# Router logits on TensorE: tokens as the stationary operand, with the split partial sums, their SBUF copy and the merging matmul removed

A Trainium2 kernel in raw Bass, reviewed for correctness before it was run.

## The reference

~~~python
import jax, jax.numpy as jnp
from jax import lax
import numpy as np
D_MODEL = 1024
BATCH = 1
SEQ = 256
DEPTH = 1
CONV_WIDTH = 512
CONV_KERNEL = 3
N_HEADS = 8
HEAD_DIM = 64
ATTN_WIDTH = N_HEADS * HEAD_DIM
MOBA_BLOCK = 256
MOBA_TOPK = 3
QUERY_CHUNK = 32
N_GROUPS = 4
EXPERTS_PER_GROUP = 8
N_EXPERTS = N_GROUPS * EXPERTS_PER_GROUP
EXPERT_TOPK = 2
D_EXPERT = 256
LN_EPS = 1e-5
IN_COLS = 3 * CONV_WIDTH + 3 * ATTN_WIDTH + 2 * D_MODEL
SPLITS = [CONV_WIDTH, 2 * CONV_WIDTH, 3 * CONV_WIDTH,
          3 * CONV_WIDTH + ATTN_WIDTH, 3 * CONV_WIDTH + 2 * ATTN_WIDTH,
          3 * CONV_WIDTH + 3 * ATTN_WIDTH, 3 * CONV_WIDTH + 3 * ATTN_WIDTH + D_MODEL]
kernel_name = 'hybrid_conv_moba_hmoe'
def layer_norm(x, g, b):
    xf = x.astype(jnp.float32)
    mu = jnp.mean(xf, axis=-1, keepdims=True)
    var = jnp.mean(jnp.square(xf - mu), axis=-1, keepdims=True)
    return ((xf - mu) * lax.rsqrt(var + LN_EPS) * g + b).astype(x.dtype)
def causal_depthwise_conv(u, w):
    return lax.conv_general_dilated(
        u, w[:, None, :].astype(u.dtype), window_strides=(1,),
        padding=[(CONV_KERNEL - 1, 0)], dimension_numbers=('NWC', 'WIO', 'NWC'),
        feature_group_count=u.shape[-1])
def alibi_slopes():
    return jnp.asarray(2.0 ** (-8.0 * np.arange(1, N_HEADS + 1) / N_HEADS), jnp.float32)
def moba_attention(q, k, v, slopes):
    nb_, h_, s_, hd = q.shape
    s_pad = -(-s_ // MOBA_BLOCK) * MOBA_BLOCK
    pad = ((0, 0), (0, 0), (0, s_pad - s_), (0, 0))
    nblk = s_pad // MOBA_BLOCK
    kb = jnp.pad(k, pad).reshape(nb_, h_, nblk, MOBA_BLOCK, hd)
    vb = jnp.pad(v, pad).reshape(nb_, h_, nblk, MOBA_BLOCK, hd)
    kmean = jnp.mean(kb, axis=3)
    topk = min(MOBA_TOPK, nblk)
    n_chunks = s_ // QUERY_CHUNK
    qc = q.reshape(nb_, h_, n_chunks, QUERY_CHUNK, hd).transpose(2, 0, 1, 3, 4)
    scale = HEAD_DIM ** -0.5
    bidx = jnp.arange(nb_)[:, None, None, None]
    hidx = jnp.arange(h_)[None, :, None, None]
    offs = jnp.arange(MOBA_BLOCK)
    blk_ids = jnp.arange(nblk)
    def chunk_step(args):
        ci, qi = args
        t = ci * QUERY_CHUNK + jnp.arange(QUERY_CHUNK)
        own = (ci * QUERY_CHUNK) // MOBA_BLOCK
        gate = jnp.einsum('bhqd,bhnd->bhqn', qi, kmean).astype(jnp.float32)
        gate = jnp.where(blk_ids < own, gate, -jnp.inf)
        _, sel = lax.top_k(gate, topk)
        sel_valid = sel < own
        k_sel = kb[bidx, hidx, sel]
        v_sel = vb[bidx, hidx, sel]
        pos_past = sel[..., None] * MOBA_BLOCK + offs
        s_past = jnp.einsum('bhqd,bhqnkd->bhqnk', qi, k_sel).astype(jnp.float32) * scale
        s_past = s_past - slopes[:, None, None, None] * (t[:, None, None] - pos_past)
        s_past = jnp.where(sel_valid[..., None], s_past, -jnp.inf)
        k_own = lax.dynamic_slice_in_dim(kb, own, 1, axis=2)[:, :, 0]
        v_own = lax.dynamic_slice_in_dim(vb, own, 1, axis=2)[:, :, 0]
        pos_own = own * MOBA_BLOCK + offs
        s_own = jnp.einsum('bhqd,bhkd->bhqk', qi, k_own).astype(jnp.float32) * scale
        s_own = s_own - slopes[:, None, None] * (t[:, None] - pos_own)
        s_own = jnp.where(pos_own <= t[:, None], s_own, -jnp.inf)
        scores = jnp.concatenate(
            [s_past.reshape(nb_, h_, QUERY_CHUNK, topk * MOBA_BLOCK), s_own], axis=-1)
        p = jax.nn.softmax(scores, axis=-1).astype(v.dtype)
        p_past = p[..., :topk * MOBA_BLOCK].reshape(nb_, h_, QUERY_CHUNK, topk, MOBA_BLOCK)
        p_own = p[..., topk * MOBA_BLOCK:]
        return (jnp.einsum('bhqnk,bhqnkd->bhqd', p_past, v_sel)
                + jnp.einsum('bhqk,bhkd->bhqd', p_own, v_own))
    out = lax.map(chunk_step, (jnp.arange(n_chunks), qc))
    return out.transpose(1, 2, 0, 3, 4).reshape(nb_, h_, s_, hd)
def hybrid_mixer(x, w_in, conv_w, w_out_conv, w_out_attn, w_o, slopes):
    nb_, s_, _ = x.shape
    proj = jnp.einsum('bsd,dc->bsc', x, w_in)
    c_b, c_c, c_x, q, k, v, g_a, g_b = jnp.split(proj, SPLITS, axis=-1)
    y_conv = jnp.einsum('bsc,cd->bsd', c_b * causal_depthwise_conv(c_c * c_x, conv_w), w_out_conv)
    heads = lambda z: z.reshape(nb_, s_, N_HEADS, HEAD_DIM).transpose(0, 2, 1, 3)
    o = moba_attention(heads(q), heads(k), heads(v), slopes)
    o = o.transpose(0, 2, 1, 3).reshape(nb_, s_, ATTN_WIDTH)
    y_attn = jnp.einsum('bsc,cd->bsd', o, w_out_attn)
    y = jax.nn.sigmoid(g_a) * y_conv + jax.nn.sigmoid(g_b) * y_attn
    return jnp.einsum('bsd,de->bse', y, w_o)
def hierarchical_moe(x, w_router_group, w_router_expert, w_gate, w_up, w_down):
    nb_, s_, d_ = x.shape
    xt = x.reshape(-1, d_)
    g_prob = jax.nn.softmax((xt @ w_router_group).astype(jnp.float32), axis=-1)
    g_top_p, g_top = lax.top_k(g_prob, 1)
    e_logits = (xt @ w_router_expert).astype(jnp.float32).reshape(-1, N_GROUPS, EXPERTS_PER_GROUP)
    e_in_group = jnp.take_along_axis(e_logits, g_top[:, :, None], axis=1)[:, 0]
    e_top_logit, e_top = lax.top_k(e_in_group, EXPERT_TOPK)
    gate = g_top_p * jax.nn.softmax(e_top_logit, axis=-1)
    expert_id = g_top * EXPERTS_PER_GROUP + e_top
    combine = jnp.sum(jax.nn.one_hot(expert_id, N_EXPERTS, dtype=jnp.float32)
                      * gate[..., None], axis=1)
    h = (jax.nn.silu(jnp.einsum('td,edf->tef', xt, w_gate))
         * jnp.einsum('td,edf->tef', xt, w_up)
         * combine[..., None].astype(x.dtype))
    return jnp.einsum('tef,efd->td', h, w_down).reshape(nb_, s_, d_)
def setup_inputs(seed: int = 0) -> dict:
    key = jax.random.key(seed)
    ks = jax.random.split(key, 16)
    beta = (8.0 * DEPTH) ** -0.25
    nrm = lambda k, shape, sc: jax.random.normal(k, shape, jnp.float32) * sc
    ones = lambda n: jnp.ones((n,), jnp.float32)
    col_scale = jnp.concatenate([
        ones(CONV_WIDTH), ones(CONV_WIDTH), beta * ones(CONV_WIDTH),
        ones(ATTN_WIDTH), ones(ATTN_WIDTH), beta * ones(ATTN_WIDTH), ones(2 * D_MODEL)])
    return {
        'x': nrm(ks[0], (BATCH, SEQ, D_MODEL), 1.0),
        'w_in': nrm(ks[1], (DEPTH, D_MODEL, IN_COLS), D_MODEL ** -0.5) * col_scale,
        'conv_w': nrm(ks[2], (DEPTH, CONV_KERNEL, CONV_WIDTH), CONV_KERNEL ** -0.5),
        'w_out_conv': nrm(ks[3], (DEPTH, CONV_WIDTH, D_MODEL), beta * CONV_WIDTH ** -0.5),
        'w_out_attn': nrm(ks[4], (DEPTH, ATTN_WIDTH, D_MODEL), beta * ATTN_WIDTH ** -0.5),
        'w_o': nrm(ks[5], (DEPTH, D_MODEL, D_MODEL), beta * D_MODEL ** -0.5),
        'ln1_g': 1.0 + nrm(ks[6], (DEPTH, D_MODEL), 0.02),
        'ln1_b': nrm(ks[7], (DEPTH, D_MODEL), 0.02),
        'w_router_group': nrm(ks[8], (DEPTH, D_MODEL, N_GROUPS), D_MODEL ** -0.5),
        'w_router_expert': nrm(ks[9], (DEPTH, D_MODEL, N_EXPERTS), D_MODEL ** -0.5),
        'w_gate': nrm(ks[10], (DEPTH, N_EXPERTS, D_MODEL, D_EXPERT), beta * D_MODEL ** -0.5),
        'w_up': nrm(ks[11], (DEPTH, N_EXPERTS, D_MODEL, D_EXPERT), beta * D_MODEL ** -0.5),
        'w_down': nrm(ks[12], (DEPTH, N_EXPERTS, D_EXPERT, D_MODEL), beta * D_EXPERT ** -0.5),
        'ln2_g': 1.0 + nrm(ks[13], (DEPTH, D_MODEL), 0.02),
        'ln2_b': nrm(ks[14], (DEPTH, D_MODEL), 0.02),
    }
def reference(x, w_in, conv_w, w_out_conv, w_out_attn, w_o, ln1_g, ln1_b,
              w_router_group, w_router_expert, w_gate, w_up, w_down, ln2_g, ln2_b):
    alpha = (2.0 * DEPTH) ** 0.25
    slopes = alibi_slopes()
    for l in range(DEPTH):
        mix = hybrid_mixer(x, w_in[l], conv_w[l], w_out_conv[l], w_out_attn[l], w_o[l], slopes)
        x = layer_norm(alpha * x + mix, ln1_g[l], ln1_b[l])
        ffn = hierarchical_moe(x, w_router_group[l], w_router_expert[l], w_gate[l], w_up[l], w_down[l])
        x = layer_norm(alpha * x + ffn, ln2_g[l], ln2_b[l])
    return x
_drawn_inputs = setup_inputs
def setup_inputs(seed=0):
    import zlib
    import numpy as np
    out = dict(_drawn_inputs(seed))
    spreads = {}
    factors = {'ln1_b': 2.755, 'ln2_g': 7.51, 'ln2_b': 7.873, 'ln1_g': 2.675}
    for name, (base, spread) in spreads.items():
        noise = np.random.default_rng([zlib.crc32(name.encode()), seed]).standard_normal(out[name].shape)
        drawn = base * np.exp(spread * noise) if base else spread * noise
        out[name] = __import__('jax').numpy.asarray(drawn.astype(out[name].dtype))
    for name, factor in factors.items():
        out[name] = (out[name] * factor).astype(out[name].dtype)
    return out
~~~

## The kernel before

This version passed the check below.

Parts that the change does not touch are left out, as marked.

~~~python
import numpy as np
import concourse.bass as bass
from concourse import mybir
from contextlib import ExitStack
F32 = mybir.dt.float32
F32R = mybir.dt.float32r
BF16 = mybir.dt.bfloat16
I32 = mybir.dt.int32
ALU = mybir.AluOpType
ACT = mybir.ActivationFunctionType
AX = mybir.AxisListType
P = 128
SEQ, DM = 256, 1024
TT = SEQ // P
KC = DM // P
CW, AW = 512, 512
CC = CW // P
NH, HD = 8, 64
NG, EPG, DE = 4, 8, 256
NE = NG * EPG
FC = DE // P
QE = 4
NQ = NE // QE
SLOTS = P // QE
NL = NG + NE
EPS = 1e-5
ALPHA = 2.0 ** 0.25
SCALE = HD ** -0.5
MASKED = -1e30
MAX_ROUNDS = NQ + TT * SEQ // SLOTS
N_CONSTS = 11
N_SMALL = 16 * 7
FAR = 1000000
COL_B, COL_C, COL_X, COL_Q, COL_K, COL_V = (CW * i for i in range(6))
COL_GA = 3 * CW + 3 * AW
COL_GB = COL_GA + DM
GRP = 2 * P
NRAW, NSPL = 2, 4
HALF = 512
X1_PARTS = TT
Y_PIECES = ((4, 0, HALF), (5, HALF, HALF + HALF // 2), (6, HALF + HALF // 2, DM))
NY = len(Y_PIECES)
WARM_X, WARM_UNIT, WARM_NORM = 4, 4, 4
WARM_ROUND = 4, 3
WARM_LAST = 2, 4, 6
WARM_ROUTE = 9
KHALF = KC // 2
KPARTS = ((0, 1), (1, 2), (2, KHALF), (KHALF, 6), (6, KC))
XG_BANK = 4, 7, 5, 4, 7
GATE_PARTS = ((0, 2), (2, KHALF), (KHALF, KC))
NK = len(KPARTS)
def hybrid_block(nc, x, w_in, conv_w, w_out_conv, w_out_attn, w_o, ln1_g, ln1_b,
# ... lines 53 to 68 left out
    with ctx:
        def sb(name, shape, dt=F32, where=ctx):
            return where.enter_context(nc.sbuf_tensor(name, shape, dt))
        def sem(name):
            return ctx.enter_context(nc.semaphore(name))
# ... lines 74 to 100 left out
        gu0 = sb("gu0", [P, QE, 2, KC, DE])
        dn_scope = ExitStack()
        qT = sb("qT", [P, CC, SEQ], where=dn_scope)
        kT = sb("kT", [P, CC, SEQ], where=dn_scope)
# ... lines 105 to 117 left out
        convw = sb("convw", [P, CC, 3], where=dn_scope)
        dn_scope.close()
        dn = sb("dn", [P, QE, FC, DM])
        zx_scope = ExitStack()
        zx = sb("zx", [P, TT, DM], where=zx_scope)
        zx_scope.close()
        x1T_scope = ExitStack()
        sb("x1T_gap", [P, 5 * KC * DE], where=x1T_scope)
        x1T = sb("x1T", [P, KC, SEQ], where=x1T_scope)
        x1T_scope.close()
        mix_scope = ExitStack()
        xh = sb("xh", [P, KC, SEQ], F32R, mix_scope)
        xl = sb("xl", [P, KC, SEQ], F32R, mix_scope)
# ... lines 131 to 133 left out
        wl = sb("wl", [P, NSPL, KC * P], F32R, mix_scope)
        mix_scope.close()
        gu1 = sb("gu1", [P, QE, 2, KC, DE])
        z_scope = ExitStack()
        zh = sb("zh", [P, CC, SEQ], F32R, z_scope)
        zl = sb("zl", [P, CC, SEQ], F32R, z_scope)
        z_scope.close()
        dn_z_scope = ExitStack()
        dn_z = sb("dn_z", [P, FC, DM], where=dn_z_scope)
        dn_z_scope.close()
        lng = sb("lng", [P, DM])
        lnb = sb("lnb", [P, DM])
        o_scope = ExitStack()
        oh = sb("oh", [P, CC, SEQ], F32R, o_scope)
        ol = sb("ol", [P, CC, SEQ], F32R, o_scope)
        o_scope.close()
        dn_o_scope = ExitStack()
        dn_o = sb("dn_o", [P, FC, DM], where=dn_o_scope)
        dn_o_scope.close()
        ln_row = sb("ln_row", [P, 2, DM])
        y_scope = ExitStack()
        yh = sb("yh", [P, 2, SEQ], F32R, y_scope)
        yl = sb("yl", [P, 2, SEQ], F32R, y_scope)
        y_scope.close()
        lT_scope = ExitStack()
        lT = sb("lT", [P, TT, P], where=lT_scope)
        lT_scope.close()
        xg_scope = ExitStack()
        xg = sb("xg", [P, KC, P], where=xg_scope)
        xg_scope.close()
        tab_scope = ExitStack()
        sb("tab_gap", [P, KHALF * P], where=tab_scope)
        rounds_f = sb("rounds_f", [P, 4, 16], where=tab_scope)
        passed = sb("passed", [P, MAX_ROUNDS + 1, NQ], where=tab_scope)
        chosen = sb("chosen", [P, TT, NE], BF16, tab_scope)
        quad_f = sb("quad_f", [P, MAX_ROUNDS + 1], where=tab_scope)
        rounds_i = sb("rounds_i", [P, 1, 16], I32, tab_scope)
        tab_scope.close()
        h_scope = ExitStack()
        hs = sb("hs", [P, DE], where=h_scope)
        sb("h_gap", [P, DM - DE - FC * P], where=h_scope)
        hT = sb("hT", [P, FC, P], where=h_scope)
        h_scope.close()
        ys = sb("ys", [P, DM])
        comb_scope = ExitStack()
        hot = sb("hot", [P, TT, 2, NE], BF16, comb_scope)
        part = sb("part", [P, TT, NE], where=comb_scope)
        share = sb("share", [P, 2, TT, NG + 1], where=comb_scope)
        comb_scope.close()
        sg_scope = ExitStack()
        sg = sb("sg", [P, DE], where=sg_scope)
        sg_scope.close()
        yt1_scope = ExitStack()
        yt1 = sb("yt1", [P, SEQ], where=yt1_scope)
        yt1_scope.close()
        put = sb("put", [P, SEQ])
        raw1_scope = ExitStack()
        raw1 = sb("raw1", [P, KC * GRP], where=raw1_scope)
        raw1_scope.close()
        x1p = sb("x1p", [P, TT, KC, P])
        sig_scope = ExitStack()
        sig = sb("sig", [P, 2, 2 * SEQ], where=sig_scope)
        sig_scope.close()
        offs_scope = ExitStack()
        offs = sb("offs", [P, TT, NL], where=offs_scope)
        sb("offs_gap", [P, DM - TT * NL], where=offs_scope)
        route_scope = ExitStack()
        wr_scope = ExitStack()
        wr = sb("wr", [P, KC, 2 * NL], where=wr_scope)
        rsum_b = sb("rsum_b", [P, 2 * NL], where=wr_scope)
        wr_scope.close()
        rt_scope = ExitStack()
        rt = sb("rt", [P, 4, TT, NL], where=rt_scope)
        top = sb("top", [P, TT, 8], where=rt_scope)
        top_id = sb("top_id", [P, TT, 8], mybir.dt.uint32, rt_scope)
        sb("rt_gap", [P, 336], where=rt_scope)
        before = sb("before", [P, P], BF16, route_scope)
        ones_b = sb("ones_b", [P, P], BF16, route_scope)
        zeros_b = sb("zeros_b", [P, P], BF16, route_scope)
        expert_id = sb("expert_id", [P, NE], mybir.dt.uint32, route_scope)
        group_key = sb("group_key", [P, NG], where=route_scope)
        neg_mean = sb("neg_mean", [P, TT], where=route_scope)
        both = sb("both", [P, NL], where=route_scope)
        sb("route_gap", [P, 88], where=route_scope)
        round_id = sb("round_id", [P, MAX_ROUNDS + 1], where=route_scope)
        route_scope.close()
        rt_scope.close()
        offs_scope.close()
        dn_r = sb("dn_r", [P, FC, DM])
        bank = [ctx.enter_context(nc.psum_tensor(f"bank{i}", [P, HALF], F32)) for i in range(8)]
        gu = [gu0, gu1]
        raw = [raw0, raw1]
        yt = [yt0, yt1]
        dn_early = [dn_z, dn_o, dn_x, dn_r]
        NE_EARLY = len(dn_early)
        result = gu0[:, 0, 0, :, :].rearrange("p k c -> p (k c)").rearrange("p (t d) -> p t d", t=TT)
        spare = gu0[:, 0, 1, :, :].rearrange("p k c -> p (k c)")
        scaled, less_scaled, centred = (spare[:, i * HALF:(i + 1) * HALF] for i in range(3))
        by_rstd, by_mean = (gu0[:, 1, i, 0, 0:TT * P].rearrange("p (t s) -> p t s", t=TT) for i in range(2))
# ... lines 233 to 279 left out
        yh_done = sem("yh_done")
        yl_done = sem("yl_done")
        dve_link = sem("dve_link")
        nmax_done = sem("nmax_done")
        moment_done = sem("moment_done")
        rstd_done = sem("rstd_done")
        z_sb = [sem(f"z_sb{t}") for t in range(TT)]
        neg_mean_done = sem("neg_mean_done")
        x1p_done = sem("x1p_done")
        acc_done = sem("acc_done")
        wrb_done = sem("wrb_done")
        bias_ps = sem("bias_ps")
        bias_read = sem("bias_read")
        x1_done = sem("x1_done")
        x1T_ps = sem("x1T_ps")
        parts_ps = sem("parts_ps")
        lT_done = sem("lT_done")
        logit_ps = sem("logit_ps")
        gexp_in = sem("gexp_in")
        gexp_done = sem("gexp_done")
        routed = sem("routed")
        chosen_done = sem("chosen_done")
        offs_read = sem("offs_read")
        rank_ps = sem("rank_ps")
        rank_read = sem("rank_read")
        rounds_done = sem("rounds_done")
        quads_done = sem("quads_done")
        y_link = sem("y_link")
        rstd2_done = sem("rstd2_done")
        scaled_done = sem("scaled_done")
        centred_done = sem("centred_done")
        diag_done = sem("diag_done")
# ... lines 312 to 329 left out
        added = sem("added")
        phase_a = ([("q", 0), ("q", 1), ("k", 0), ("k", 1), ("v", 0), ("v", 1)]
                   + [(n, c) for c in range(CC // 2) for n in ("cc", "cx", "cb")])
        lead = [("ga", 0), ("gb", 0), ("ca", 0)]
        NA = len(phase_a)
        PB = NA + len(lead)
        JP = KC // 2
        START = {"q": COL_Q, "k": COL_K, "v": COL_V, "cc": COL_C, "cx": COL_X, "cb": COL_B,
                 "ga": COL_GA, "gb": COL_GB}
        sequence = (phase_a + lead
                    + [x for j in range(JP - 1) for x in (("ga", j + 1), ("gb", j + 1), ("ca", j + 1), ("wo", j))]
                    + [("wo", JP - 1)])
        UNITS = 2 * len(sequence)
        U0 = 2 * PB
        UPJ = 8
        APART_AT = P // 2
        AHEAD = NSPL - 2
        UA = 12
        LAST_PROBS = UA + 3 * CC
        assert UPJ % NSPL == 0 and UNITS == U0 + UPJ * (JP - 1) + 2
        def unit(n):
            return sequence[n // 2][0], 2 * sequence[n // 2][1] + n % 2
        def evacuated(n):
            mine = ("q", "k", "v", "cc")
            on_act = unit(n)[0] in mine
            return on_act, sum((unit(m)[0] in mine) == on_act for m in range(n + 1))
        block = ctx.enter_context(nc.Block())
        @block.sync
        def _(sp):
            def load_pair(slot, kind, idx, first=False):
                s = raw_in[slot]
# ... lines 361 to 430 left out
                        load_dn_early(2)
            n = len(sequence) - 1
            sp.wait_ge(lo_done, 2 * (n - NRAW + 1))
            load_pair(n % NRAW, *sequence[n])
            sp.wait_ge(unit_done, UNITS - 6)
            load_gu(1, 1, [0], parts=[1])
            sp.wait_ge(lo_done, UNITS - 2)
            load_gu(1, 1, [1], parts=[0])
            sp.wait_ge(unit_done, UNITS - 4)
            load_dn_early(0)
            load_dn_early(1)
            sp.wait_ge(unit_done, UNITS - 2)
            load_gu(1, 1, [2, 3], parts=[0])
            sp.wait_ge(acc_done, 2 * TT)
            load_gu(1, 1, [3], parts=[1])
            sp.wait_ge(parts_ps, TT)
            load_gu(1, 1, [2], parts=[1])
            sp.wait_ge(offs_read, TT)
            load_dn_early(3, slice(0, 1))
            sp.wait_ge(x1p_done, TT)
            load_gu(1, 1, [0], parts=[0])
            sp.wait_ge(rank_ps, 1)
            sp.wait_ge(gexp_in, 1)
            load_dn_early(3, slice(1, FC))
            def through(q):
                return sp.value_load(bounds[0:1, bass.ds(q, 1)], min_val=1, max_val=MAX_ROUNDS)
            sp.wait_ge(rounds_done, 1)
            over = through(1)
            for i, (lo, hi) in enumerate(GATE_PARTS):
                ks = slice(lo, hi)
                sp.wait_ge(gate_ps[i], over)
# ... lines 462 to 493 left out
        def _(pool):
            linked = [0]
            def link(ins):
                linked[0] += 1
                ins.then_inc(pool_link, 1)
                pool.wait_ge(pool_link, linked[0])
            def const(ins):
                ins.then_inc(consts, 1)
            link(pool.memset(ident[:, :], 0.0))
            pool.affine_select(out=ident[:, :], in_=ident[:, :], compare_op=ALU.not_equal, fill=1.0,
                               base=0, pattern=[[-1, P]], channel_multiplier=1).then_inc(ident_done, 1)
            link(pool.iota(dist[:, 0, :], pattern=[[1, P]], base=0, channel_multiplier=-1,
                           allow_small_or_imprecise_dtypes=True))
            link(pool.affine_select(out=dist[:, 0, :], in_=dist[:, 0, :], compare_op=ALU.is_ge,
                                    fill=MASKED, base=0, pattern=[[-1, P]], channel_multiplier=1))
# ... lines 509 to 526 left out
            for dst, src in ((convw[:, :, 0], convw_v[:, :, 0]), (convw[:, :, 1], convw_v[:, :, 1]),
                             (convw[:, :, 2], convw_v[:, :, 2]), (gcol[:, :], gcol_v), (bcol[:, :], bcol_v),
                             (wrg[:, :, :], wrg_v), (wre[:, :, :], wre_v)):
                pool.dma_start(dst, src, allow_slow_non_contiguous=True).then_inc(small_in, 16)
            pool.wait_ge(consts, N_CONSTS)
            for t in range(TT):
# ... lines 533 to 543 left out
            for t in range(TT):
                into = x1n[:, t, :].rearrange("q (p k) -> q k p", k=KC)
                link(pool.tensor_tensor(into, x1p[:, t, :, :], by_chunk[0], ALU.mult))
                pool.tensor_tensor(into, into, by_chunk[1], ALU.add).then_inc(x1_done, 1)
            pool.wait_ge(x1_done, X1_PARTS)
            for i, v in enumerate((ln2_g, ln2_b)):
# ... lines 550 to 558 left out
        def _(act):
# ... lines 560 to 604 left out
            for n in range(2):
                for h in range(2):
                    act.wait_ge(first_in[h], 16)
                    ks = slice(h * KC // 2, (h + 1) * KC // 2)
                    ins = act.activation(wh[:, n, :].rearrange("p (k c) -> p k c", k=KC)[:, ks, :],
                                         raw0[:, :].rearrange("p (k c) -> p k c", k=KC)
                                         [:, ks, n * P:(n + 1) * P], ACT.Copy)
                    ins.then_inc(hi_done if h else first_hi, 1)
            for n in range(U0):
                kind, c = unit(n)
# ... lines 615 to 703 left out
            for t in range(TT):
                act.wait_ge(rstd2_done, t + 1)
                act.activation(by_rstd[:, t, :], ident[:, :], ACT.Copy, scale=rstd[:, t:t + 1]).then_inc(diag_done, 1)
                if t == 0:
                    act.wait_ge(diag_done, 1)
# ... lines 709 to 716 left out
        def _(dve):
            linked = [0]
            def link(ins):
                linked[0] += 1
                ins.then_inc(dve_link, 1)
                dve.wait_ge(dve_link, linked[0])
            def low(n, j=None):
# ... lines 724 to 730 left out
            def attention(i):
                c = i // 3
                if i % 3 == 0 and c < CC:
                    for j in range(2):
# ... lines 735 to 737 left out
                        dve.scalar_tensor_tensor(
                            sc[:, j, :, :], dist[:, :, :], float(2.0 ** (-8.0 * (2 * c + j + 1) / NH)),
                            bank[j][:, 0:3 * P].rearrange("p (b k) -> p b k", b=3),
                            ALU.mult, ALU.add).then_inc(score_sb, 1)
                    for j in range(2):
                        dve.wait_ge(score_sb, 2 * c + j + 1)
                        dve.tensor_reduce(nmax[:, j, 0:1], sc[:, j, 0, :], AX.X, ALU.max, negate=True)
                        dve.tensor_reduce(nmax[:, j, 1:2], sc[:, j, 1:3, :], AX.XY, ALU.max,
                                          negate=True).then_inc(nmax_done, 1)
                if i % 3 == 1 and c < CC:
                    dve.wait_ge(exp_done, 2 * c + 2)
# ... lines 749 to 766 left out
            for n in range(2):
                for h in range(2):
                    dve.wait_ge(hi_done if h else first_hi, n + 1)
                    ks = slice(h * KC // 2, (h + 1) * KC // 2)
                    ins = dve.tensor_tensor(wl[:, n, :].rearrange("p (k c) -> p k c", k=KC)[:, ks, :],
                                            raw0[:, :].rearrange("p (k c) -> p k c", k=KC)
                                            [:, ks, n * P:(n + 1) * P],
                                            wh[:, n, :].bitcast(F32).rearrange("p (k c) -> p k c", k=KC)[:, ks, :],
                                            ALU.subtract)
                    ins.then_inc(lo_done if h else first_lo, 1)
            for n in range(2, NSPL):
                low(n)
            def scale_router():
                dve.wait_ge(consts, N_CONSTS)
                dve.wait_ge(small_in, N_SMALL)
                dve.tensor_tensor(both[:, :], ident[:, 0:NL], ident[:, APART_AT:APART_AT + NL], ALU.add)
                for v, cols in ((wrg, slice(0, NG)), (wre, slice(NG, NL))):
                    for w, o in ((gcol, 0), (bcol, NL)):
                        ins = dve.tensor_tensor(wr[:, :, o + cols.start:o + cols.stop], v[:, :, :],
                                                w[:, :].unsqueeze(2).to_broadcast([P, KC, cols.stop - cols.start]),
                                                ALU.mult)
                link(ins)
                dve.tensor_reduce(rsum_b[:, :], wr[:, :, :].rearrange("p k c -> p c k"), AX.X,
                                  ALU.add).then_inc(wrb_done, 1)
            for n in range(U0):
                kind, c = unit(n)
                src = bank[4 + n % 2][:, 0:SEQ]
                u, cv = u_t[:, c % 2, :], cv_t[:, c % 2, :]
                if n == 8:
                    scale_router()
                if UA <= n < U0 - 2 and kind != "cb":
# ... lines 798 to 809 left out
                if kind == "cx":
                    dve.wait_ge(evac_v, evacuated(n)[1])
                    link(dve.tensor_scalar(cv, u[:, 2:], convw[:, c, 2:3], None, ALU.mult))
                    link(dve.scalar_tensor_tensor(cv, u[:, 1:1 + SEQ], convw[:, c, 1:2], cv,
                                                  ALU.mult, ALU.add))
                    link(dve.scalar_tensor_tensor(cv, u[:, 0:SEQ], convw[:, c, 0:1], cv,
                                                  ALU.mult, ALU.add))
                if n + NSPL < U0 + AHEAD:
                    low(n + NSPL)
# ... lines 819 to 823 left out
            def y_chunk(j, m, done):
# ... lines 825 to 829 left out
                dve.tensor_tensor(yt[m][:, :], sig[:, m, 0:SEQ], sig[:, m, SEQ:2 * SEQ],
                                  ALU.add).then_inc(y_done, 1)
            def y_low(j, m):
                dve.wait_ge(yh_done, 2 * j + m + 1)
# ... lines 834 to 837 left out
            def add_x(t, h):
                dve.wait_ge(unit_done, U0 + UPJ)
                dve.scalar_tensor_tensor(bank[2 * t + h][:, :], x1[:, t, h * HALF:(h + 1) * HALF], ALPHA,
                                         bank[2 * t + h][:, :], ALU.mult, ALU.add).then_inc(seeded, 1)
            for j in range(JP - 1):
                for i in range(UPJ):
# ... lines 844 to 852 left out
            def variance(t):
                link(dve.bn_aggr(moments[:, t, :], stats[:, t, :, :]))
                dve.tensor_scalar(moments[:, t, 1:2], moments[:, t, 1:2], EPS, None,
                                  ALU.add).then_inc(moment_done, 1)
            dve.wait_ge(bias_ps, 1)
            dve.tensor_copy(rsum_b[:, :], bank[4][:, 0:2 * NL]).then_inc(bias_read, 1)
            for t in range(TT):
                dve.wait_ge(z_sb[t], 1)
                dve.bn_stats(stats[:, t, 0, :], zx[:, t, 0:HALF])
                dve.wait_ge(z_sb[t], 2)
                link(dve.bn_stats(stats[:, t, 1, :], zx[:, t, HALF:DM]))
                variance(t)
            dve.memset(rounds_f[:, :, :], 0.0)
            dve.wait_ge(rstd_done, 2)
            dve.scalar_tensor_tensor(neg_mean[:, :], moments[:, :, 0], -1.0, rstd[:, :],
                                     ALU.mult, ALU.mult).then_inc(neg_mean_done, 1)
            def take_parts(t):
                dve.wait_ge(parts_ps, t + 1)
                dve.tensor_copy(lT[:, t, :], bank[4 + t][:, 0:P]).then_inc(lT_done, 1)
            take_parts(0)
            dve.wait_ge(neg_mean_done, 1)
            dve.wait_ge(bias_read, 1)
            for t in range(TT):
                ins = dve.scalar_tensor_tensor(offs[:, t, :], rsum_b[:, 0:NL], neg_mean[:, t:t + 1],
                                               rsum_b[:, NL:2 * NL], ALU.mult, ALU.add)
            take_parts(1)
            link(ins)
            def over(v, n):
                return v.unsqueeze(2).to_broadcast([P, TT, n])
            def first_max(v, key, n, top, eq, hot, scratch, op=ALU.is_equal):
                link(dve.tensor_reduce(top, v, AX.X, ALU.max))
                for t in range(TT):
                    ins = dve.scalar_tensor_tensor(eq[:, t, :], v[:, t, :], top[:, t:t + 1], key,
                                                   ALU.is_ge, ALU.mult)
                link(ins)
                link(dve.tensor_reduce(scratch, eq, AX.X, ALU.max))
                link(dve.tensor_tensor(hot, eq, over(scratch, n), op))
            logit = rt[:, 0, :, :]
            gl, el = logit[:, :, 0:NG], logit[:, :, NG:NL]
            masked = rt[:, 1, :, 0:NE]
            hot1, hot2, top1, top2 = hot[:, :, 0, :], hot[:, :, 1, :], top[:, :, 0], top[:, :, 1]
            geq, gother = (rt[:, i, 0, 0:TT * NG].rearrange("p (t g) -> p t g", g=NG) for i in (2, 3))
            gtop, tmp, gsum, w1, w2 = (rs[:, i, :] for i in range(5))
            dve.wait_ge(logit_ps, 1)
            for t in range(TT):
                ins = dve.scalar_tensor_tensor(logit[:, t, :], bank[4][:, t * NL:(t + 1) * NL],
                                               rstd[:, t:t + 1], offs[:, t, :], ALU.mult, ALU.add
                                               ).then_inc(offs_read, 1)
            dve.wait_ge(offs_read, TT)
            first_max(gl, group_key[:, :], NG, gtop, geq, gother, tmp, ALU.not_equal)
            link(dve.scalar_tensor_tensor(masked.rearrange("p t (g e) -> p t g e", g=NG),
                                          gother.unsqueeze(3).to_broadcast([P, TT, NG, EPG]), MASKED,
                                          el.rearrange("p t (g e) -> p t g e", g=NG), ALU.mult, ALU.add))
            for t in range(TT):
                ins = dve.max(top[:, t, :], masked[:, t, :])
            link(ins)
            for t in range(TT):
                ins = dve.max_index(top_id[:, t, :], top[:, t, :], masked[:, t, :])
            link(ins)
            dve.tensor_tensor(hot[:, :, :, :], expert_id[:, :].unsqueeze(1).unsqueeze(1).to_broadcast(
                [P, TT, 2, NE]), top_id[:, :, 0:2].unsqueeze(3).to_broadcast([P, TT, 2, NE]),
                ALU.is_equal).then_inc(routed, 1)
            dve.wait_ge(routed, 1)
            dve.tensor_tensor(chosen[:, :, :], hot1, hot2, ALU.add).then_inc(chosen_done, 1)
            dve.tensor_tensor(e_in[:, :, 0:NG], gl, over(gtop, NG), ALU.subtract)
            dve.tensor_tensor(e_in[:, :, NG], top2, top1, ALU.subtract).then_inc(gexp_in, 1)
            dve.wait_ge(chosen_done, 1)
            dve.wait_ge(rank_ps, 1)
            ranks = bank[5][:, 0:TT * NE].rearrange("p (t n) -> p t n", t=TT)
            link(dve.scalar_tensor_tensor(rank[:, :, :], ranks, float(FAR), chosen[:, :, :], ALU.add, ALU.mult))
            counts = bank[5][0:1, TT * NE:(TT + 1) * NE].rearrange("p (q e) -> p q e", q=NQ)
            rf, ri = rounds_f[0:1, :, :], rounds_i[0:1, 0, 0:NQ]
# ... lines 925 to 932 left out
            dve.engine_nop().then_inc(rank_read, 1)
            link(dve.tensor_scalar(ri, rf[:, 0, NQ:2 * NQ], float(SLOTS - 1), None, ALU.add))
            link(dve.tensor_scalar(ri, ri, SLOTS.bit_length() - 1, None, ALU.logical_shift_right))
            link(dve.tensor_scalar(rf[:, 0, NQ:2 * NQ], ri, 1.0, None, ALU.max))
            for i in range(3):
                d = 1 << i
                link(dve.tensor_tensor(rf[:, i + 1, NQ:2 * NQ], rf[:, i, NQ:2 * NQ],
                                       rf[:, i, NQ - d:2 * NQ - d], ALU.add))
            dve.tensor_scalar(bounds[0:1, NQ + 1:NQ + 2], rf[:, 3, 2 * NQ - 1:2 * NQ], -1.0, None, ALU.add)
            dve.tensor_copy(bounds[0:1, 0:NQ + 1], rf[:, 3, NQ - 1:2 * NQ]).then_inc(rounds_done, 1)
            n_c = MAX_ROUNDS + 1
            link(dve.tensor_tensor(passed[0:1, :, :], round_id[0:1, :].unsqueeze(2).to_broadcast([1, n_c, NQ]),
                                   rf[:, 3, NQ:2 * NQ].unsqueeze(1).to_broadcast([1, n_c, NQ]), ALU.is_ge))
            link(dve.tensor_reduce(quad_f[0:1, :], passed[0:1, :, :], AX.X, ALU.add))
            dve.tensor_scalar(quad_of[0:1, :], quad_f[0:1, :], float(NQ - 1), None, ALU.min).then_inc(quads_done, 1)
            def take_gathered(n):
                for i in range(3, NK):
                    dve.wait_ge(xg_ps, NK * n - (NK - 1) + i)
                    lo = KPARTS[i][0]
                    for k in range(*KPARTS[i]):
                        dve.tensor_scalar(xg[:, k, :], bank[XG_BANK[i]][:, (k - lo) * P:(k - lo + 1) * P],
                                          gcol[:, k:k + 1], bcol[:, k:k + 1], ALU.mult, ALU.add).then_inc(xg_v, 1)
            dve.wait_ge(gexp_done, 1)
            link(dve.tensor_reduce(gsum, e_out[:, :, 0:NG], AX.X, ALU.add))
            link(dve.scalar_tensor_tensor(w1, e_out[:, :, NG], 1.0, gsum, ALU.add, ALU.mult))
            link(dve.reciprocal(w1, w1))
            link(dve.tensor_tensor(w2, w1, e_out[:, :, NG], ALU.mult))
# ... lines 960 to 962 left out
            def weigh_slots(n, quad):
# ... lines 964 to 968 left out
                dve.tensor_scalar(rank[:, :, bass.ds(quad * QE, QE)], rank[:, :, bass.ds(quad * QE, QE)],
                                  float(-SLOTS), None, ALU.add).then_inc(round_link, 1)
            def compute(c, coming):
                dve.wait_ge(sg_done, c + 1)
# ... lines 973 to 1013 left out
            def finish(t, h):
                cols = slice(h * HALF, (h + 1) * HALF)
                dve.scalar_tensor_tensor(result[:, t, cols], result[:, t, cols], rstd[:, t:t + 1], lnb[:, cols],
                                         ALU.mult, ALU.add).then_inc(result_done[t][h], 1)
            dve.wait_ge(moment_done, 2 * TT)
            link(centre(result[:, 0, HALF:DM], 0, 1))
# ... lines 1020 to 1025 left out
        def _(pe):
# ... lines 1027 to 1070 left out
            def add_residual():
                for t in range(TT):
                    for h in range(2):
                        pe.matmul(bank[2 * t + h][:, :], ident[:, :], x1n[:, t, h * HALF:(h + 1) * HALF],
                                  start=False, stop=True, skip_group_check=True).then_inc(added, 1)
            def branches(n, j, m):
                pe.wait_ge(lo_done, UPJ * j + n + 1)
# ... lines 1078 to 1082 left out
            def attention(i):
# ... lines 1084 to 1093 left out
                if i % 3 == 0 and c < CC:
# ... lines 1095 to 1099 left out
                    for j in range(2):
                        hp = slice(HD * j, HD * (j + 1))
                        pe.matmul(bank[j][:, P:3 * P], qT[hp, c, P:SEQ], kT[hp, c, :],
                                  start=True, stop=True).then_inc(score_ps, 1)
                if i % 3 == 2 and 1 <= c <= CC:
                    d = c - 1
# ... lines 1106 to 1131 left out
            for n in range(U0):
# ... lines 1133 to 1169 left out
                if n == LAST_PROBS:
                    attention(n - UA)
            def merge(j, m, at, final=False):
                n = U0 + at + m
                pe.wait_ge(lo_done, UPJ * j + n + 1)
                pe.wait_ge(yl_done, 2 * j + m + 1)
                s = n % NSPL
                for t in range(TT):
                    for h in range(2):
                        for i, (v, w) in enumerate(((yh, wh), (yh, wl), (yl, wh))):
                            mm = pe.matmul(bank[2 * t + h][:, :], v[:, m, t * P:(t + 1) * P],
                                           w[:, s, h * HALF:(h + 1) * HALF],
                                           start=(j == 0 and m == 0 and i == 0), stop=True, skip_group_check=True)
                        if final:
                            mm.then_inc(acc_done, 1)
# ... lines 1185 to 1197 left out
                    pe.wait_ge(seeded, 2 * TT)
                for m in range(2):
                    merge(j, m, 6)
            pe.wait_ge(sig_done, 2 * JP)
            pe.wait_ge(wrb_done, 1)
            pe.matmul(bank[4][:, 0:2 * NL], ones[:, :], rsum_b[:, :], start=True, stop=True).then_inc(bias_ps, 1)
            for m in range(2):
                merge(JP - 1, m, 0, m == 1)
            def transpose_tile(t):
                pe.wait_ge(z_sb[t], 2)
                for k in range(KC):
                    mm = pe.transpose(bank[4 + 2 * t + k // 4][:, (k % 4) * P:(k % 4 + 1) * P],
                                      zx[:, t, k::KC], ident[:, :])
                    if k % 4 == 3:
                        mm.then_inc(x1T_ps, 1)
            def logit_parts(t):
                for k in range(KC):
                    if t and k % KHALF == 0:
                        pe.wait_ge(bank_free[6 + k // KHALF], 1)
                    at = APART_AT * (k % 2)
                    mm = pe.matmul(bank[4 + t][at:at + NL, 0:P], wr[:, k, 0:NL], x1T[:, k, t * P:(t + 1) * P],
                                   start=(k < 2), stop=(k >= KC - 2), skip_group_check=True)
                mm.then_inc(parts_ps, 1)
            def logits(t):
                pe.wait_ge(lT_done, t + 1)
                return pe.matmul(bank[4][:, t * NL:(t + 1) * NL], lT[:, t, :], both[:, :],
                                 start=True, stop=True, skip_group_check=True)
            pe.wait_ge(bias_read, 1)
            transpose_tile(0)
            transpose_tile(1)
            for b in (4, 5):
                pe.wait_ge(bank_free[b], 1)
            logit_parts(0)
            logit_parts(1)
            logits(0)
            logits(1).then_inc(logit_ps, 1)
            pe.wait_ge(moment_done, TT)
            zero_sums()
            stay_warm(WARM_ROUTE)
            pe.wait_ge(routed, 1)
            for n, tiles in enumerate(([(before, 0)], [(ones_b, 0), (before, 1)], [(ones_b, 0), (ones_b, 1)])):
                for w, t in tiles:
                    for i in range(2):
                        mm = pe.matmul(bank[5][:, n * NE:(n + 1) * NE], w[:, :], hot[:, t, i, :],
                                       start=((w, t) == tiles[0] and i == 0), stop=((w, t) == tiles[-1] and i == 1))
            mm.then_inc(rank_ps, 1)
            def gather(c, parts):
                for i in parts:
                    lo, hi = KPARTS[i]
                    if i >= 3:
                        pe.wait_ge(xg_a, KHALF * c + i - 2)
# ... lines 1249 to 1262 left out
            def dn_of(q, e):
                if (q, e) == (3, 0):
                    return dn_r
                return dn_early[e] if q == 1 else dn[:, e, :, :]
            def quad(q, first, half, loads, last_quad):
                    w = gu[half]
                    end = pe.alloc_register(f"end{q}")
                    with pe.Fori(first, end) as c:
# ... lines 1271 to 1335 left out
                        def scatter(i, tiles=range(TT)):
# ... lines 1337 to 1340 left out
                            for t in tiles:
                                pe.matmul(bank[2 * t + lo // HALF][:, lo % HALF:lo % HALF + hi - lo],
                                          put[:, t * P:(t + 1) * P], ys[:, lo:hi], start=False, stop=True,
                                          skip_group_check=True).then_inc(added, 1)
                        if last_quad:
                            down(0, [0])
# ... lines 1347 to 1374 left out
            pe.matmul(bank[4][:, :], by_mean[:, 0, :], less_scaled, start=False, stop=True,
                      skip_group_check=True).then_inc(normed_ps[0], 1)
            pe.wait_ge(diag_done, 3)
            pe.wait_ge(centred_done, 1)
            pe.matmul(bank[7][:, :], by_rstd[:, 1, :], centred, start=False, stop=True,
                      skip_group_check=True).then_inc(normed_ps[1], 1)
_INS = ['x', 'w_in', 'conv_w', 'w_out_conv', 'w_out_attn', 'w_o', 'ln1_g', 'ln1_b',
        'w_router_group', 'w_router_expert', 'w_gate', 'w_up', 'w_down', 'ln2_g', 'ln2_b']
def kernel(**inputs):
# ... lines 1384 to 1389 left out
    for name in _INS:
        a = _np.ascontiguousarray(inputs[name])
        arrays[f"in_{name}"] = a
        args.append(nc.dram_tensor(f"in_{name}", a.shape, _mybir.dt.from_np(a.dtype),
                                   kind="ExternalInput").ap())
    args.append(nc.dram_tensor("out_0", (1, SEQ, DM), _mybir.dt.float32, kind="ExternalOutput").ap())
# ... lines 1396 to 1399 left out
~~~

## The change

The router used to form transposed partial logits in two partition halves, copy them to SBUF as `lT`, and merge and transpose them with a matmul against `both`. The new version holds `x1T` stationary and streams `wr`, so each token tile's logits land directly as [token, logit] in `bank[4 + t]` after eight accumulating matmuls. This removes a PSUM-to-SBUF-to-PE round trip, two semaphores and two SBUF buffers. VectorE reads the logits straight from PSUM, and `route_gap` grows to keep the later buffers in place.

~~~diff
--- before.py
+++ after.py
@@ -154,11 +154,8 @@
         y_scope = ExitStack()
         yh = sb("yh", [P, 2, SEQ], F32R, y_scope)
         yl = sb("yl", [P, 2, SEQ], F32R, y_scope)
         y_scope.close()
-        lT_scope = ExitStack()
-        lT = sb("lT", [P, TT, P], where=lT_scope)
-        lT_scope.close()
         xg_scope = ExitStack()
         xg = sb("xg", [P, KC, P], where=xg_scope)
         xg_scope.close()
         tab_scope = ExitStack()
@@ -212,10 +209,9 @@
         zeros_b = sb("zeros_b", [P, P], BF16, route_scope)
         expert_id = sb("expert_id", [P, NE], mybir.dt.uint32, route_scope)
         group_key = sb("group_key", [P, NG], where=route_scope)
         neg_mean = sb("neg_mean", [P, TT], where=route_scope)
-        both = sb("both", [P, NL], where=route_scope)
-        sb("route_gap", [P, 88], where=route_scope)
+        sb("route_gap", [P, 128], where=route_scope)
         round_id = sb("round_id", [P, MAX_ROUNDS + 1], where=route_scope)
         route_scope.close()
         rt_scope.close()
         offs_scope.close()
@@ -291,10 +287,8 @@
         bias_ps = sem("bias_ps")
         bias_read = sem("bias_read")
         x1_done = sem("x1_done")
         x1T_ps = sem("x1T_ps")
-        parts_ps = sem("parts_ps")
-        lT_done = sem("lT_done")
         logit_ps = sem("logit_ps")
         gexp_in = sem("gexp_in")
         gexp_done = sem("gexp_done")
         routed = sem("routed")
@@ -341,9 +335,8 @@
                     + [("wo", JP - 1)])
         UNITS = 2 * len(sequence)
         U0 = 2 * PB
         UPJ = 8
-        APART_AT = P // 2
         AHEAD = NSPL - 2
         UA = 12
         LAST_PROBS = UA + 3 * CC
         assert UPJ % NSPL == 0 and UNITS == U0 + UPJ * (JP - 1) + 2
@@ -442,9 +435,9 @@
             sp.wait_ge(unit_done, UNITS - 2)
             load_gu(1, 1, [2, 3], parts=[0])
             sp.wait_ge(acc_done, 2 * TT)
             load_gu(1, 1, [3], parts=[1])
-            sp.wait_ge(parts_ps, TT)
+            sp.wait_ge(logit_ps, TT)
             load_gu(1, 1, [2], parts=[1])
             sp.wait_ge(offs_read, TT)
             load_dn_early(3, slice(0, 1))
             sp.wait_ge(x1p_done, TT)
@@ -778,9 +771,8 @@
                 low(n)
             def scale_router():
                 dve.wait_ge(consts, N_CONSTS)
                 dve.wait_ge(small_in, N_SMALL)
-                dve.tensor_tensor(both[:, :], ident[:, 0:NL], ident[:, APART_AT:APART_AT + NL], ALU.add)
                 for v, cols in ((wrg, slice(0, NG)), (wre, slice(NG, NL))):
                     for w, o in ((gcol, 0), (bcol, NL)):
                         ins = dve.tensor_tensor(wr[:, :, o + cols.start:o + cols.stop], v[:, :, :],
                                                 w[:, :].unsqueeze(2).to_broadcast([P, KC, cols.stop - cols.start]),
@@ -865,18 +857,13 @@
             dve.memset(rounds_f[:, :, :], 0.0)
             dve.wait_ge(rstd_done, 2)
             dve.scalar_tensor_tensor(neg_mean[:, :], moments[:, :, 0], -1.0, rstd[:, :],
                                      ALU.mult, ALU.mult).then_inc(neg_mean_done, 1)
-            def take_parts(t):
-                dve.wait_ge(parts_ps, t + 1)
-                dve.tensor_copy(lT[:, t, :], bank[4 + t][:, 0:P]).then_inc(lT_done, 1)
-            take_parts(0)
             dve.wait_ge(neg_mean_done, 1)
             dve.wait_ge(bias_read, 1)
             for t in range(TT):
                 ins = dve.scalar_tensor_tensor(offs[:, t, :], rsum_b[:, 0:NL], neg_mean[:, t:t + 1],
                                                rsum_b[:, NL:2 * NL], ALU.mult, ALU.add)
-            take_parts(1)
             link(ins)
             def over(v, n):
                 return v.unsqueeze(2).to_broadcast([P, TT, n])
             def first_max(v, key, n, top, eq, hot, scratch, op=ALU.is_equal):
@@ -892,11 +879,11 @@
             masked = rt[:, 1, :, 0:NE]
             hot1, hot2, top1, top2 = hot[:, :, 0, :], hot[:, :, 1, :], top[:, :, 0], top[:, :, 1]
             geq, gother = (rt[:, i, 0, 0:TT * NG].rearrange("p (t g) -> p t g", g=NG) for i in (2, 3))
             gtop, tmp, gsum, w1, w2 = (rs[:, i, :] for i in range(5))
-            dve.wait_ge(logit_ps, 1)
+            dve.wait_ge(logit_ps, TT)
             for t in range(TT):
-                ins = dve.scalar_tensor_tensor(logit[:, t, :], bank[4][:, t * NL:(t + 1) * NL],
+                dve.scalar_tensor_tensor(logit[:, t, :], bank[4 + t][:, 0:NL],
                                                rstd[:, t:t + 1], offs[:, t, :], ALU.mult, ALU.add
                                                ).then_inc(offs_read, 1)
             dve.wait_ge(offs_read, TT)
             first_max(gl, group_key[:, :], NG, gtop, geq, gother, tmp, ALU.not_equal)
@@ -1209,29 +1196,22 @@
                     mm = pe.transpose(bank[4 + 2 * t + k // 4][:, (k % 4) * P:(k % 4 + 1) * P],
                                       zx[:, t, k::KC], ident[:, :])
                     if k % 4 == 3:
                         mm.then_inc(x1T_ps, 1)
-            def logit_parts(t):
+            def logits(t):
                 for k in range(KC):
                     if t and k % KHALF == 0:
                         pe.wait_ge(bank_free[6 + k // KHALF], 1)
-                    at = APART_AT * (k % 2)
-                    mm = pe.matmul(bank[4 + t][at:at + NL, 0:P], wr[:, k, 0:NL], x1T[:, k, t * P:(t + 1) * P],
-                                   start=(k < 2), stop=(k >= KC - 2), skip_group_check=True)
-                mm.then_inc(parts_ps, 1)
-            def logits(t):
-                pe.wait_ge(lT_done, t + 1)
-                return pe.matmul(bank[4][:, t * NL:(t + 1) * NL], lT[:, t, :], both[:, :],
-                                 start=True, stop=True, skip_group_check=True)
+                    mm = pe.matmul(bank[4 + t][:, 0:NL], x1T[:, k, t * P:(t + 1) * P], wr[:, k, 0:NL],
+                                   start=(k == 0), stop=(k == KC - 1))
+                mm.then_inc(logit_ps, 1)
             pe.wait_ge(bias_read, 1)
             transpose_tile(0)
             transpose_tile(1)
             for b in (4, 5):
                 pe.wait_ge(bank_free[b], 1)
-            logit_parts(0)
-            logit_parts(1)
             logits(0)
-            logits(1).then_inc(logit_ps, 1)
+            logits(1)
             pe.wait_ge(moment_done, TT)
             zero_sums()
             stay_warm(WARM_ROUTE)
             pe.wait_ge(routed, 1)
~~~

## The check

The check is the build for the chip, then a run in the instruction-level simulator with its race detector on. The run must end, and the outputs must be finite and agree with the reference within bounds. The ways it can end:

A. it passes
B. a data race: two accesses to the same memory (SBUF, PSUM or DRAM) that nothing orders, a PSUM bank conflict among them
C. a semaphore race: a wait that different increments can meet, or an increment or clear that is not ordered with a wait and can change what the wait sees
D. deadlock or hang: instructions wait on each other for ever, whether the build finds the cycle, the simulator stops, or the run times out
E. NaN or inf turns up in an output or on the way
F. wrong values: finite, but they differ from the reference by more than the check allows
G. a read of memory that was never written or still holds another tile's data, or an access out of bounds
H. the build refuses the kernel: no space, an operand or instruction that the hardware rules do not allow, or a check of the builder such as low-precision accumulation
I. the chip stops the program with an error

## The review, before the run

**Shapes and arithmetic.** `x1T[:, k, t * P:(t + 1) * P]` is [128, 128] and `wr[:, k, 0:NL]` is [128, 36]. The product is [128 tokens, 36], summed over k = 0..7, which is the layout the VectorE step expects. Both operands stay F32 with the same k layout. Only the summation order changes, from even and odd k summed apart to one chain, so top-k flips are unlikely.

**Accumulation flags.** Each tile has its own bank, with `start=(k == 0)` and `stop=(k == KC - 1)`. Clearing the written-bits of bank 5 cannot touch the group in bank 4. All 128 partitions and 36 columns are written before any read. The latest earlier writes to banks 4 and 5 are the transposes and the bias product, each complete.

**Banks before the logits.** The bias product in bank 4 is read before `pe.wait_ge(bias_read, 1)`. Transposes of tile 0 fill banks 4 and 5, and both `bank_free` waits precede `logits(0)`. Tile 1 waits for `bank_free[6]` at k = 0 and `bank_free[7]` at k = 4. These waits also cover the `x1T` chunks being read.

**`logit_ps`.** It now receives one increment per tile, 2 in all. VectorE and SP both wait for `TT` = 2, and only PE increments it. No visible wait still asks for 1.

**Overlay of `rt` on `wr`.** `rt` starts where `wr` did, so the first logit write lands on `wr[:, 0, :]`. `dve.wait_ge(logit_ps, TT)` comes before both writes. The k = 0 reads of tile 1 are therefore finished, and waiting for only 1 would have raced.

**Overlay of `x1T` on `gu1`.** The gap of 5·KC·DE puts `x1T` at `gu1[:, 2, 1]`. SP reloads that part after `logit_ps` reaches 2, when all PE reads are done.

**SBUF placement.** If allocations round up to 32 bytes, `both` took 144 → 160 bytes, which is 40 floats, and 40 + 88 = 128. The new gap of 128 keeps `round_id` at float 2048 from `offs`, exactly past `dn_r`. `lT` sat in its own closed scope, so removing it shifts nothing.

**`offs`.** `link(ins)` now follows the two `offs` operations directly and still links the second one. `offs_read` still gets two increments, before the load of `dn_r[:, 0]` and before `first_max`.

**Bank 5 reuse.** The rank matmuls write bank 5 after `pe.wait_ge(routed, 1)`. VectorE has passed `dve.wait_ge(offs_read, TT)` before it raises `routed`, so its read of tile 1's logits is ordered first.

**Lost ordering.** PE formerly learned through `lT_done` that VectorE had passed the `rstd_done` wait. Now it knows only `moment_done` before `zero_sums()` and `stay_warm(WARM_ROUTE)`. `zero_sums` should write banks 0..3, whose evacuation is covered by the `z_sb` waits in `transpose_tile`. Banks 6 and 7 are covered by `bank_free`.

**Least trust.** The bank that `stay_warm(WARM_ROUTE)` writes is not shown. Before the change, bank 5 was idle at that point and bank 4 held the logits. Now VectorE may be reading `bank[5][:, 0:NL]` while the warm-up matmuls run. A warm-up target of bank 5 would be an unordered write against that read. Banks 6, 7 or 0..3 would not race with that read. Bank 4 is excluded, because the old version would already have raced there. Bank 5 is possible but less natural for scratch, since projection units and ranks use it.

**Deadlock.** PE now waits on fewer things, and SP's wait depends only on PE and on the evacuation of the transposes. No cycle appears.

Chances: A 82%, B 9%, C 1%, D 2%, E 1%, F 2%, G 1%, H 2%, I 0%.

Forecast: A

## The result

The version passed the check. It also gave the right result on a Trainium2 chip.

## An earlier try

An earlier version of this change failed with a data race:

~~~text
RaceCondition: Single-core race (core 0)
WRITE(rt) without proper synchronization with prior op READ(wr) which is PE instruction #1354, but this WRITE is only synchronized with PE instructions through #1353.
Prior Instruction I-2981 :  PE Matmult wait:S[bank_free6]>=1 out=[dt.float32@bank5_set:[[512, 128], [1, 36]]] in=[dt.float32@wr_set:[[576, 128], [1, 36]], dt.float32@x1T_set+128:[[2048, 128], [1, 128]]] start_tensor_calc=True stop_tensor_calc=False tile_size=(128, 128) tile_position=(0, 0) 
Current Instruction I-1233 : DVE TensorScalarPtr wait:S[logit_ps]>=1 out=[dt.float32@rt_set:[[288, 128], [1, 36]]] in=[dt.float32@bank4_set:[[512, 128], [1, 36]], dt.float32@rstd_set:[[2, 128], [1, 1]], dt.float32@offs_set:[[72, 128], [1, 36]]] op0=AluOpType.mult reverse0=False op1=AluOpType.add reverse1=False apply_transpose=False is_tensor_scalar_addr=False is_scalar_tensor_tensor=True is_tensor_tensor_scan=False negate_second_output=False  update:S[offs_read]++1
~~~

From that version to this one:

~~~diff
--- before.py
+++ after.py
@@ -874,20 +874,20 @@
                 link(ins)
                 link(dve.tensor_reduce(scratch, eq, AX.X, ALU.max))
                 link(dve.tensor_tensor(hot, eq, over(scratch, n), op))
             logit = rt[:, 0, :, :]
             gl, el = logit[:, :, 0:NG], logit[:, :, NG:NL]
             masked = rt[:, 1, :, 0:NE]
             hot1, hot2, top1, top2 = hot[:, :, 0, :], hot[:, :, 1, :], top[:, :, 0], top[:, :, 1]
             geq, gother = (rt[:, i, 0, 0:TT * NG].rearrange("p (t g) -> p t g", g=NG) for i in (2, 3))
             gtop, tmp, gsum, w1, w2 = (rs[:, i, :] for i in range(5))
+            dve.wait_ge(logit_ps, TT)
             for t in range(TT):
-                dve.wait_ge(logit_ps, t + 1)
                 dve.scalar_tensor_tensor(logit[:, t, :], bank[4 + t][:, 0:NL],
                                                rstd[:, t:t + 1], offs[:, t, :], ALU.mult, ALU.add
                                                ).then_inc(offs_read, 1)
             dve.wait_ge(offs_read, TT)
             first_max(gl, group_key[:, :], NG, gtop, geq, gother, tmp, ALU.not_equal)
             link(dve.scalar_tensor_tensor(masked.rearrange("p t (g e) -> p t g e", g=NG),
                                           gother.unsqueeze(3).to_broadcast([P, TT, NG, EPG]), MASKED,
                                           el.rearrange("p t (g e) -> p t g e", g=NG), ALU.mult, ALU.add))
             for t in range(TT):
~~~

## Which parts matter

Each of these was run through the same check:

- the change without its part at lines 295 to 345 (from `parts_ps = sem("parts_ps")`) of the kernel before: passed the check

## Why

The riskiest place is SBUF shared between `rt` and `wr`. `wr_scope` closes before `rt_scope` opens, so both start at the same address. `wr` holds `2 * NL` = 72 floats per k and `logit` is `rt[:, 0, :, :]`. VectorE's write for tile 0 therefore covers floats 0..35, exactly `wr[:, 0, 0:NL]`. The write for tile 1 covers floats 36..71, which the logit matmuls do not read.

PE reads `wr[:, k, 0:NL]` twice, once per tile. The last reader of the k = 0 slice is the first matmul of `logits(1)`. `dve.wait_ge(logit_ps, TT)` before both writes puts them behind that read.

The earlier try decides this. It differed only in having `dve.wait_ge(logit_ps, t + 1)` inside the loop, and it failed with a race. The reported reader writes `bank5`, reads `x1T_set+128`, has `start_tensor_calc=True` and waits on `bank_free6`. In `logits`, that is t = 1, k = 0. The reported write is to `rt_set` from `bank4_set`, which is t = 0. PE #1353, the instruction just before that reader, carries tile 0's increment, so a wait for 1 orders nothing after it.

The per-tile wait is right for the PSUM data, since tile 0's logits are complete. It is wrong for the destination, which tile 1 still reads as an operand. In the old code this could not arise: the two final matmuls read `lT` and `both`, and every read of `wr` preceded them.

`x1T` has the same kind of overlay. Its gap of `5 * KC * DE` places it on part 1 of index 2 of `gu1`. `sp.wait_ge(logit_ps, TT)` stands before `load_gu(1, 1, [2], parts=[1])`, so the load follows both tiles' reads. A wait for 1 there would let the load overwrite `x1T` under tile 1's matmuls (not run).

The PSUM groups are separate: `bank[4 + t][:, 0:NL]` gives each tile its bank, and `start=(k == 0)` begins it afresh. The Trainium skill's PSUM page says such a start clears the written-bits of the whole bank in the quadrants written. Bits left by the transposes therefore cannot make the first product add to stale data. Without that start, the bits could matter (not run).

The rank matmuls write bank 5 after `pe.wait_ge(routed, 1)`. VectorE raises `routed` only after `dve.wait_ge(offs_read, TT)`, so its read of tile 1's logits has finished.

The second term, `offs`, is kept by `link(ins)`, which still follows the loop that writes it. The second loop drops `ins =`, which is harmless because `offs_read` guards the next use.

Removing `both` and widening `route_gap` from 88 to 128 keeps `round_id` in place if tiles round up to 32 bytes, since 36 floats become 40. That rounding is not shown, though the pass is consistent with it.

The run without lines 295 to 345 kept the old semaphores and `APART_AT` and also passed. Deleting those names was cleanup.

The evidence does not name the banks that `stay_warm(WARM_ROUTE)` and `zero_sums()` touch. The pass shows only that the detector found no unordered access there.

## On a chip

The version gave the right result on a Trainium2 chip, so little is left open for the values. No status or timing of that run is shown. The Trainium skill's PSUM page says two engines on one bank and quadrant at once raise an error while the run still ends, so the bank of the unseen warm-up matmuls rests on the simulator's detector and on that one result.

## The review in hindsight

The forecast was right, and the deciding step is the paragraph on the overlay of `rt` on `wr`. It says the first logit write lands on `wr[:, 0, :]` and that "waiting for only 1 would have raced". The earlier try did exactly that and failed on exactly that pair of accesses, with the reader at t = 1, k = 0.

The review reached this from the printed code: `wr_scope.close()` stands before `rt` is allocated, and tile 1's matmuls read `wr` after tile 0's. It made the same check for `x1T` under `gu1` and for the SP wait.

It put its largest doubt on the bank of `stay_warm(WARM_ROUTE)`, whose code is left out. Marking that as unseen was fair, and no race was reported there.

One detail could have been sharper. Only tile 0's write overlaps columns that the logit matmuls read, because tile 1's write lands on the second 36 columns of k = 0. That does not change the conclusion.

## What to carry to other kernels

When a change makes a consumer read results earlier, check what the consumer's output overwrites as well as whether its input is ready. A per-tile wait can be right for the data and still let the write land on an operand that the next tile's matmuls read, as the earlier try showed. Where two buffers share an address through closed scopes, find the last use of the old one on each engine and DMA, and check that the writer waits for a semaphore value that proves that use finished.
